# A change to a kernel

A Trainium2 kernel in Tile. Each change is traced through the code before it is run; then its result is given, and at the end why.

## The inputs

From the reference program:

~~~python
D_MODEL = 1024
BATCH = 1
SEQ = 1024
DEPTH = 2
HEAD_DIM = 64
N_HEADS = D_MODEL // HEAD_DIM
HEADS_A = 3 * N_HEADS // 8
HEADS_B = N_HEADS // 4
KV_HEADS_B = HEADS_B // 2
HEADS_C = N_HEADS - HEADS_A - HEADS_B
DILATED_PAIRS = ((128, 1), (512, 4), (2048, 16))
WINDOW_B = 128
MLSTM_CHUNK = 64
CONV_WIDTH = 5
FORGET_BIAS_LO = 3.0
FORGET_BIAS_HI = 6.0
N_BUCKETS = 32
REL_MAX_DIST = 1024
D_FF = -(-8 * D_MODEL // (3 * 256)) * 256
PLE_DIM = 256
EPS = 1e-6
NEG = -1e30
COL_SIZES = (HEADS_A * HEAD_DIM,) * 3 + (HEADS_B * HEAD_DIM, KV_HEADS_B * HEAD_DIM, KV_HEADS_B * HEAD_DIM) + (HEADS_C * HEAD_DIM,) * 4 + (4 * HEADS_C,)
D_IN = sum(COL_SIZES)
kernel_name = "hybrid_dilated_swa_mlstm_encoder"
_drawn_inputs = setup_inputs
def setup_inputs(seed: int = 0) -> dict:
    key = jax.random.key(seed)
    ks = jax.random.split(key, 16)
    f32 = jnp.float32
    def nrm(k, shape, s):
        return jax.random.normal(k, shape, f32) * s
    fb = jnp.linspace(FORGET_BIAS_LO, FORGET_BIAS_HI, HEADS_C, dtype=f32)
    zb = jnp.zeros((HEADS_C,), f32)
    return {
        'x': nrm(ks[0], (BATCH, SEQ, D_MODEL), 1.0),
        'p': nrm(ks[1], (DEPTH, BATCH, SEQ, PLE_DIM), 1.0),
        'rel_bias': nrm(ks[2], (N_BUCKETS, HEADS_A + HEADS_B), 0.2),
        'attn_norm': 1.0 + nrm(ks[3], (DEPTH, D_MODEL), 0.05),
        'w_in': nrm(ks[4], (DEPTH, D_MODEL, D_IN), D_MODEL ** -0.5),
        'qk_conv': nrm(ks[5], (DEPTH, CONV_WIDTH, 2 * HEADS_C * HEAD_DIM), CONV_WIDTH ** -0.5),
        'gate_bias': jnp.concatenate([zb, fb, zb, fb])[None] + nrm(ks[6], (DEPTH, 4 * HEADS_C), 0.1),
        'sink_logits': nrm(ks[7], (DEPTH, HEADS_B), 0.5),
        'mlstm_norm': 1.0 + nrm(ks[8], (DEPTH, HEADS_C * HEAD_DIM), 0.05),
        'w_out': nrm(ks[9], (DEPTH, D_MODEL, D_MODEL), D_MODEL ** -0.5),
        'ffn_norm': 1.0 + nrm(ks[10], (DEPTH, D_MODEL), 0.05),
        'w_up': nrm(ks[11], (DEPTH, D_MODEL, 2 * D_FF), D_MODEL ** -0.5),
        'w_down': nrm(ks[12], (DEPTH, D_FF, D_MODEL), D_FF ** -0.5),
        'ple_proj': nrm(ks[13], (DEPTH, PLE_DIM, D_MODEL), PLE_DIM ** -0.5),
        'ple_gate': nrm(ks[14], (DEPTH, D_MODEL, D_MODEL), D_MODEL ** -0.5),
        'final_norm': 1.0 + nrm(ks[15], (D_MODEL,), 0.05),
    }
def setup_inputs(seed=0):
    import zlib
    import numpy as np
    out = dict(_drawn_inputs(seed))
    spreads = {}
    factors = {'sink_logits': 64.0, 'rel_bias': 2.682}
    for name, (base, spread) in spreads.items():
        noise = np.random.default_rng([zlib.crc32(name.encode()), seed]).standard_normal(out[name].shape)
        drawn = base * np.exp(spread * noise) if base else spread * noise
        out[name] = __import__('jax').numpy.asarray(drawn.astype(out[name].dtype))
    for name, factor in factors.items():
        out[name] = (out[name] * factor).astype(out[name].dtype)
    return out
~~~

## The kernel

This version passes the check below. Parts that the changes do not touch are left out, as marked.

~~~python
import math
from contextlib import ExitStack
import numpy as np
import concourse.bass as bass
import concourse.tile as tile
from concourse import bacc as _bacc
from concourse import mybir
from concourse._compat import with_exitstack
from concourse.bass_utils import run_bass_kernel_spmd
from concourse.masks import make_identity
F32 = mybir.dt.float32
F32R = mybir.dt.float32r
AF = mybir.ActivationFunctionType
OP = mybir.AluOpType
AX = mybir.AxisListType
PSUM = bass.MemoryType.PSUM
DRAM = bass.MemoryType.DRAM
P = 128
S = 1024
D = 1024
DEPTH = 2
HD = 64
HA, HB, HC = 6, 4, 6
DFF = 2816
NFF = DFF // P
PLE = 256
NB = 32
EPS = 1e-6
# ... lines 29 to 35 stand in the diff
NHEAD = 3
NLATE = 1
NIN = 26
def ap_of(base, dims, offset):
    return bass.AP(base.tensor, base.offset + offset, dims)
def mix(*streams):
    live = [[0.0, i, g, rate] for i, (g, rate) in enumerate(streams)]
    now = 0.0
    while live:
        for s in sorted(live, key=lambda e: e[:2]):
            try:
                cost = next(s[2])
# ... lines 48 to 58 left out
    for _ in g:
        pass
class Trunk:
    def __init__(self, ctx, tc, t):
# ... lines 63 to 69 left out
        self.ps = ent(tc.tile_pool(name="ps", bufs=1, space=PSUM))
        self.dram = ent(tc.tile_pool(name="dram", bufs=1, space=DRAM))
        self.att = None
# ... lines 73 to 78 left out
        self.beside = False
# ... lines 80 to 85 left out
    def nm(self, s):
        self.n += 1
        return f"{s}{self.n}"
    def slot(self, s, dt=F32):
        return self.big.tile([P, S], dt, tag="s4", name=self.nm(s))
    def aslot(self, s, dt=F32):
        return self.att.tile([P, S], dt, tag="a4", name=self.nm(s), bufs=7)
    def half(self, s, dt=F32):
        return self.sm.tile([P, 512], dt, tag="s2", name=self.nm(s), bufs=10)
    def bank(self, s, tag="a"):
        return self.ps.tile([P, 512], F32, tag=tag, name=self.nm(s), bufs=6 if tag == "a" else 2)
# ... lines 97 to 100 left out
    def split(self, pair, src, cs=slice(0, 512), eng=None):
        nc = self.nc
        hi, lo = pair
# ... lines 104 to 110 left out
    def load(self, j):
        nc = self.nc
        while self.idma < min(len(self.jobs), self.limit):
# ... lines 114 to 118 left out
            for src in srcs:
                w = self.slot("wr")
                dst = w[:, :n]
                if len(shape) == 2:
                    dst = dst.rearrange("p (f c) -> p f c", f=shape[0])
# ... lines 124 to 137 left out
    def factors(self, j, skip=0):
        nc = self.nc
        self.load(j)
        (a, b), _ = self.raw.pop(j)
        self.isplit = j + 1
        ops = self.hl[j] = []
        lo, hi = slice(0, 512), slice(512, 1024)
        def put(src):
            w = self.slot("wf", F32R)
            ops.append((w[:, lo], w[:, hi]))
            self.split(ops[-1], src)
        for cs in (lo, hi)[skip:]:
# ... lines 150 to 170 left out
    def product(self, hl, rhs, hf, ps, c0=0):
        nc = self.nc
        hi, lo = hl
        n = len(rhs)
        for k, r in enumerate(rhs):
            rh, rl = r[hf]
            ks = slice(c0 + k * P, c0 + k * P + P)
# ... lines 178 to 185 left out
        for hf in halves:
# ... lines 187 to 197 left out
    def setup(self):
        nc, t, c = self.nc, self.t, self.const
        self.ident = c.tile([P, P], F32, name="ident")
        make_identity(nc, self.ident)
        one = self.half("one")[:, 0:P]
# ... lines 203 to 207 left out
    def settings(self):
# ... lines 209 to 213 left out
        nc.vector.tensor_scalar(self.mnorm, self.mnorm, 0.5, None, OP.mult)
        self.gbias = c.tile([64, DEPTH, 2], F32, name="gbias")
        nc.sync.dma_start(self.gbias, t["gbias"])
        self.sink = c.tile([P, DEPTH * HB], F32, name="sink")
        nc.sync.dma_start(self.sink, ap_of(t["sink"], [[0, P], [1, DEPTH * HB]], 0))
        self.nsink = c.tile([P, DEPTH * HB], F32, name="nsink")
        nc.vector.tensor_scalar(self.nsink, self.sink, -1.0, None, OP.mult)
# ... lines 221 to 232 stand in the diff
            nc.sync.dma_start(rb[g * NB : g * NB + NB, g * (HA + HB) : (g + 1) * (HA + HB)], t["rel_bias"])
        nc.sync.dma_start(mk[:n], t["bandmask"])
# ... lines 235 to 250 stand in the diff
        self.yd = self.dram.tile([S, (HA + HC) * HD], F32, name="yd")
        self.sgd = self.dram.tile([3, P, S], F32, name="sgd")
        self.gd = self.dram.tile([NFF, P, S], F32, name="gd")
# ... lines 254 to 260 stand in the diff
        a = acc[k % 2]
        if k < 2:
            nc.scalar.activation(a, xs, AF.Square)
        else:
            sq = self.half("sq")[:, : xs.shape[-1]]
            nc.scalar.activation(sq, xs, AF.Square)
            (nc.gpsimd if k in (2, 4) else nc.vector).tensor_tensor(a, a, sq, OP.add)
    def rsqrt(self, r, v, t, scale):
        nc = self.nc
        nc.scalar.activation(r, v, AF.Ln, scale=scale, bias=self.eps)
        nc.vector.tensor_scalar(t, v, -0.5 * scale, -0.5 * EPS, OP.mult, OP.add)
        nc.scalar.activation(r, r, AF.Exp, scale=-0.5)
        nc.vector.tensor_tensor(t, t, r, OP.mult)
# ... lines 274 to 280 left out
        ps = self.bank("pn")[:, :n]
# ... lines 282 to 291 left out
    def normed(self, x, gi, r, h, hf):
        nc = self.nc
        cs = slice(hf * 512, hf * 512 + 512)
        for k in range(KT):
            y = self.half("ny")
            h[k][hf] = tuple(self.rhs.tile([P, 512], F32R, tag="hl", name=self.nm("h")) for _ in range(2))
            hi, lo = h[k][hf]
            nc.vector.scalar_tensor_tensor(y, x[k][:, cs], self.g[:, gi, k : k + 1], r, OP.mult, OP.mult)
            nc.scalar.copy(hi, y)
            if k % 2:
                nc.gpsimd.tensor_tensor(lo, y, hi.bitcast(F32), OP.subtract)
            else:
                nc.vector.tensor_tensor(lo, y, hi.bitcast(F32), OP.subtract)
    def ev_copy(self, dst, scale=None):
        nc = self.nc
        def f(hf, cs, ps):
            if self.r and self.beside:
                nc.scalar.copy(dst[:, cs], ps)
                nc.gpsimd.tensor_tensor(dst[:, cs], dst[:, cs], self.r[hf], OP.mult)
            elif self.r:
                nc.vector.scalar_tensor_tensor(dst[:, cs], ps, scale or 1.0, self.r[hf], OP.mult, OP.mult)
            elif scale is None:
                nc.scalar.copy(dst[:, cs], ps)
# ... lines 315 to 320 stand in the diff
            if self.r:
# ... lines 322 to 362 stand in the diff
                if 0 <= u < n:
                    r = stages[s](units[u])
# ... lines 365 to 396 stand in the diff
            p, g, T = u
            cost = 0.0
            if g == 0 and T == 0:
# ... lines 400 to 437 stand in the diff
            for b in range(n // P):
                nc.tensor.transpose(pt[:, b * P : b * P + P], pr[:, b * P : b * P + P], self.ident)
            pT = self.half("pT")
            nc.scalar.copy(pT[:, :wide], pt[:, :wide])
            nc.vector.tensor_copy(pT[:, wide:n], pt[:, wide:n])
            st[u] = (pT, wide, us)
            return 109.0 * (n // P)
# ... lines 445 to 451 stand in the diff
                w0 = e * wide
                if g == 0 and T == 7:
                    nc.tensor.matmul(o[0:64], pT[:, w0 : w0 + 64], va[:, 7, e, :], start=True, stop=True)
                    nc.tensor.matmul(o[64:128], pT[:, w0 + 64 : w0 + 128], va[:, 0, e, :], start=True, stop=True)
# ... lines 456 to 464 stand in the diff
            if g == 0 and T < 7:
                nc.sync.dma_start(ud[64 + T * P : 192 + T * P], flat)
# ... lines 467 to 480 stand in the diff
            nc.vector.reciprocal(w[:, 3], u[:, :, 64])
            y = self.half("ya")
            nc.vector.tensor_tensor(y[:, :384].rearrange("p (h d) -> p h d", d=HD), u[:, :, 0:64],
                                    w[:, 3].unsqueeze(2).broadcast_to([P, HA, HD]), OP.mult)
            nc.sync.dma_start(self.yd[T * P : T * P + P, 0:384], y[:, :384])
        last = None
        for T in range(NCH):
            yield 15000.0
            us = []
            for g in range(3):
                ug = self.half("u3")
                nc.sync.dma_start(ug[:, : HA * 66], self.ud[g, T * P : T * P + P])
# ... lines 493 to 499 left out
            nc.scalar.activation(w[:, 0:3], w[:, 0:3], AF.Exp, scale=-1.0)
            us = [u[:, :, 0:65] for u in us]
            for g in range(3):
                nc.vector.tensor_tensor(us[g], us[g], w[:, g].unsqueeze(2).broadcast_to([P, HA, 65]), OP.mult)
            nc.gpsimd.tensor_tensor(us[0], us[0], us[1], OP.add)
            nc.gpsimd.tensor_tensor(us[0], us[0], us[2], OP.add)
            if last:
                join(*last)
            last = T, w, us[0]
# ... lines 509 to 515 stand in the diff
            tile = self.att.tile([P, 3 * n], F32, tag="va", name=self.nm("va"), bufs=2)
            bs = [tile[:, n + i * 768 : n + i * 768 + 768] for i in range(2)]
            for i in range(2):
                self.toeplitz(bs[i].rearrange("p (h w) -> p h w", h=2), 3, HA + 2 * i, 2, 384, 127, P)
            va = tile[:, :n].rearrange("p (t h d) -> p t h d", t=NCH, h=2)
            nc.gpsimd.memset(va[:, :, :, 64:65], 1.0)
            more = self.att.tile([P, 3, S], F32R, tag="va", name=self.nm("qk"), bufs=2)
            room = [more[:, i] for i in range(3)] + [self.aslot("qk", F32R) for _ in range(3)]
            room += [self.slot("qk", F32R) for _ in range(2)]
            kb, qb = z.pop("kb"), [z.pop("qb0"), z.pop("qb1")]
# ... lines 526 to 589 stand in the diff
                pv = po[:, : HB * 65].rearrange("p (h d) -> p h d", d=65)
                nc.vector.tensor_tensor(mb, mb, pv[:, :, 64], OP.add)
                nc.vector.reciprocal(mb, mb)
                y = self.half("yb")
# ... lines 594 to 603 stand in the diff
            for f in range(2):
                nc.tensor.transpose(pt[:, f * P : f * P + P], y[:, f * P : f * P + P], self.ident)
            cs = slice((T % 4) * P, (T % 4) * P + P)
            for f in range(2):
                self.split(yT[6 + f][T // 4], pt[:, f * P : f * P + P], cs)
# ... lines 609 to 615 stand in the diff
            ys = []
            for j in range(4):
                y = self.slot("yr")
                nc.sync.dma_start(y[:, :768], self.yd[(4 * i + j) * P : (4 * i + j) * P + P])
                yc = y[:, 384:768].rearrange("p (h d) -> p h d", d=HD)
                nc.gpsimd.tensor_tensor(yc, yc, self.rc[:, 4 * i + j].unsqueeze(2).broadcast_to([P, HC, HD]), OP.mult)
                ys.append(y)
            for f in range(6):
                if f >= 3:
                    sg = self.half("sg")
                    nc.sync.dma_start(sg, self.sgd[f - 3][:, i * 512 : i * 512 + 512])
                pt = self.bank("pyt")
# ... lines 628 to 635 left out
    def conv(self, li, j, z):
# ... lines 637 to 640 left out
        for i in (0, 1, 3, 4):
            s = i - 2
            lo, hi = max(0, -s), min(S, S - s)
            nc.vector.scalar_tensor_tensor(a[:, lo:hi], z[:, lo + s : hi + s], w[:, i : i + 1], a[:, lo:hi], OP.mult, OP.add)
        for cs in (slice(0, 512), slice(512, 1024)):
# ... lines 646 to 649 left out
    def gates(self, li, ig, fg):
# ... lines 651 to 668 left out
        for r0, st in ((0, 1), (32, -1)):
# ... lines 670 to 699 left out
        for i, q in enumerate((q1, q2)):
            for n in range(2):
# ... lines 702 to 704 left out
                src = ps.rearrange("p (c q d r) -> p c q d r", c=4, q=2, d=2)
# ... lines 706 to 712 left out
    def group_c(self, li, va, q, k):
# ... lines 714 to 716 left out
        st = self.att.tile([P, NCH, 3, 2, 65], F32, tag="va", name=self.nm("cst"), bufs=2)
# ... lines 718 to 727 left out
        def advance(c, d, ke):
# ... lines 729 to 733 left out
            new, old = st[:, n, :, d], st[:, c, :, d]
            nc.vector.tensor_tensor(new, old, self.alt[:, d, :, c : c + 1].broadcast_to([P, 3, 65]), OP.mult)
            pv = pl[:, :390].rearrange("p (a e x) -> p a e x", a=3, e=2)
            for o in range(2):
                hp = slice(o * 64, o * 64 + 64)
# ... lines 739 to 763 left out
        def score(c):
            e = keep["e", c]
            cs = slice(c * P, c * P + P)
            for i in range(2):
                ps = self.bank("pss")
                hp = slice(i * 64, i * 64 + 64)
# ... lines 770 to 776 left out
            for i in range(2):
                ps = self.bank("psi")
                hp = slice(i * 64, i * 64 + 64)
# ... lines 780 to 782 left out
                pv = ps[:, :390].rearrange("p (h d x) -> p h d x", h=3, d=2)
# ... lines 784 to 788 left out
        def weigh(c):
            pt, it = keep.pop(("e", c)), keep.pop(("p", c))
# ... lines 791 to 815 left out
    def plan_all(self):
        t = self.t
        for li in range(DEPTH):
# ... lines 819 to 828 left out
            for _ in SPANS[li == DEPTH - 1][1:]:
                for f in range(KT):
                    self.plan((S,), t["ple_gate"][li, f])
    def mixers(self, li, h, after, yT, x):
        nc = self.nc
        hs = (0, 1)
        z = {}
        def plain(*names, new=self.slot, after=()):
# ... lines 837 to 843 stand in the diff
                    evs.append(self.ev_copy(tls[n], 0.125 if n[0] == "q" else None))
            yield from self.dense(h, hs, *evs, after=after)
            z.update(tls)
        if self.r:
            spare = self.att.tile([P, 4, 512], F32, tag="va", name=self.nm("qk"), bufs=2)
            self.spare = [spare[:, i] for i in range(4)]
        drain(plain(("v", 0), ("q", 0), ("k", 0), new=self.aslot, after=after))
        def project():
            ig, fg = self.slot("ig"), self.slot("fg")
            def evg(hf, cs, ps):
                for dst, p0 in ((ig, 0), (fg, 64)):
                    if self.r:
                        nc.vector.tensor_tensor(dst[0:64, cs], ps[p0 : p0 + 64], self.r[hf][p0 : p0 + 64], OP.mult)
                    else:
                        nc.scalar.copy(dst[0:64, cs], ps[p0 : p0 + 64])
            yield from self.dense(h, hs, evg)
            z["gates"] = (ig, fg)
            del ig, fg
            self.weng = nc.gpsimd
            for p in (1, 2):
                for n in "vqk":
                    yield from plain((n, p), new=self.aslot if p == 2 and n != "v" else self.slot)
            while ("q", 2) in z and ("v", 2) in z:
                yield None
            vc = self.att.tile([P, 3, NCH, 2, 65], F32, tag="va", name=self.nm("vc"), bufs=2)
            nc.gpsimd.memset(vc[:, :, :, :, 64:65], 1.0)
# ... lines 870 to 876 stand in the diff
                self.beside = True
                yield from plain("zc")
                self.beside = False
                out.append(self.conv(li, j, z.pop("zc")))
            z["kc"], z["qc"] = out[:3], out[3:]
            for j in range(3):
                tl = self.slot("sg")
                def evo(hf, cs, ps):
                    if self.r:
                        nc.vector.tensor_tensor(tl[:, cs], ps, self.r[hf], OP.mult)
                        ps = tl[:, cs]
# ... lines 888 to 911 left out
        for _ in range(KT):
            yT.append([tuple(self.rhs.tile([P, 512], F32R, tag="hl", name=self.nm("y")) for _ in range(2)) for _ in range(2)])
        drain(self.turn(li, yT))
        src = self.t["x"] if li == 0 else self.xd
# ... lines 916 to 962 left out
    def layer(self, li, h, after):
        nc, t, tc = self.nc, self.t, self.tc
        yT, x = [], []
        with tc.tile_pool(name=f"att{li}", bufs=1) as self.att:
# ... lines 967 to 975 left out
        with tc.tile_pool(name=f"fs{li}", bufs=2) as self.fs, tc.tile_pool(name=f"ffn{li}", bufs=24) as gp:
            return self.feed(li, x, acc, rt, gp, fill)
    def right(self, x, gi, r, rt, gp=None):
        nc = self.nc
        r = r()
        hf = int(gp is not None)
        cs = slice(hf * 512, hf * 512 + 512)
        h0, h1 = slice(0, 512), slice(512, 1024)
        K2 = KT // 2
        def put(name, src, k, pool=self.rhs, eng=nc.vector):
            hi, lo = (pool.tile([P, 512], F32R, tag="hl", name=self.nm("r")) for _ in range(2))
            nc.scalar.copy(hi, src)
            eng.tensor_tensor(lo, src, hi.bitcast(F32), OP.subtract)
            rt.setdefault(name, []).append((hi, lo))
# ... lines 990 to 1020 left out
        hi, lo = w
        ps = self.bank("pd")
# ... lines 1023 to 1038 left out
        add = lambda out, a, b, op=OP.add: nc.vector.tensor_tensor(out, a, b, op)
# ... lines 1040 to 1049 left out
        ps = self.part(ops[3], rt["t3"])
# ... lines 1051 to 1054 left out
        for hf, (g, t) in enumerate(((g0, u), (g1, v))):
# ... lines 1056 to 1060 left out
        h0, h1 = slice(0, 512), slice(512, 1024)
# ... lines 1062 to 1154 left out
    def feed(self, li, x, acc, rt, gp, fill):
        nc, t = self.nc, self.t
        hs = (0, 1)
        j0, after = self.njob, None
        self.njob += NFF
        self.limit = self.njob
        ps = [self.part(w, rt[n]) for w, n in zip(self.hl[j0], ("b11", "b21"))]
        r = self.rstd(acc)
        heads = [self.head(ps)]
        for f in range(1, 1 + NHEAD):
            ops = []
            for cs in (slice(0, 512), slice(512, 1024)):
                a, hi, lo = (gp.tile([P, 512], dt, tag="hl", name=self.nm("wf")) for dt in (F32, F32R, F32R))
# ... lines 1168 to 1197 left out
        for k in range(PLE // P):
            for hf in hs:
                pr = self.half("pr")
# ... lines 1201 to 1203 left out
        for i in range(4):
            pr = self.half("pr")
# ... lines 1206 to 1209 left out
        for hf in hs:
# ... lines 1211 to 1220 left out
        for c0, c1 in zip(ends, ends[1:]):
# ... lines 1222 to 1255 left out
    def trunk(self, out):
# ... lines 1257 to 1264 left out
        for hf in range(2):
# ... lines 1266 to 1286 left out
        def scale(hf):
# ... lines 1288 to 1299 left out
        after = [[unpin, lambda: split(1)], [], [self.logs], [lambda: scale(0)], [self.settings, self.tables, lambda: scale(1), free], [self.copies]]
        for li in range(DEPTH):
            h, after = self.layer(li, h, after)
            self.r = None
@with_exitstack
def trunk_kernel(ctx, tc, t, out):
    Trunk(ctx, tc, t).trunk(out)
# ... lines 1307 to 1323 stand in the diff
    return np.ascontiguousarray(
        w.reshape(l, kk // P, P, ff // P, P).transpose(0, 3, 2, 1, 4).reshape(l, ff // P, P, kk))
def layout(x, p, rel_bias, attn_norm, w_in, qk_conv, gate_bias, sink_logits, mlstm_norm, w_out, ffn_norm, w_up, w_down,
           ple_proj, ple_gate, final_norm):
    a = lambda v: np.asarray(v, np.float32)
    x, p, w_in, gate_bias = a(x), a(p), a(w_in), a(gate_bias)
    qa, ka, va, qb, kb, vb, qc, kc, vc, oc, gc = np.split(w_in, np.cumsum([384, 384, 384, 256, 128, 128, 384, 384, 384, 384]), axis=2)
    qb = np.concatenate([qb[:, :, h * 64 : h * 64 + 64] for h in (0, 2, 1, 3)], axis=2)
    gw = np.zeros((DEPTH, D, P), np.float32)
    gb = np.zeros((64, DEPTH, 2), np.float32)
    for i, r in enumerate((0, 64, 32, 96)):
# ... lines 1335 to 1337 left out
    col = lambda v: a(v).reshape(-1, KT, P).transpose(2, 0, 1)
    an, fn = col(attn_norm), col(ffn_norm)
    onehot, mask = bucket_table()
    w_out = a(w_out)
    w_out = np.concatenate([w_out[:, 0:384], w_out[:, 640:1024], w_out[:, 384:640]], axis=1)
    return {
# ... lines 1344 to 1346 left out
        "norms": np.ascontiguousarray(np.stack([an[:, 0], fn[:, 0], an[:, 1], fn[:, 1], col(final_norm)[:, 0]], axis=1)),
        "w_in": lay_weight(np.concatenate(
            heads[:3] + [gw] + heads[3:] + [vc, kc, qc, oc, vb, kb, qb], axis=2)),
        "convw": np.ascontiguousarray(a(qk_conv).reshape(DEPTH, 5, 6, P).transpose(3, 0, 2, 1)[:, :, [3, 4, 5, 0, 1, 2]]),
        "gbias": gb,
        "sink": a(sink_logits),
        "mnorm": np.ascontiguousarray(a(mlstm_norm).reshape(DEPTH, 3, P).transpose(2, 0, 1)),
        "w_out": lay_weight(w_out),
        "w_up": lay_weight(a(w_up)),
        "w_down": a(w_down).reshape(DEPTH, NFF, P, D),
# ... lines 1357 to 1363 stand in the diff
    arrays = layout(**inputs)
    nc = _bacc.Bacc("TRN2", target_bir_lowering=False, num_devices=1)
    t = {k: nc.dram_tensor(k, v.shape, mybir.dt.from_np(v.dtype), kind="ExternalInput").ap() for k, v in arrays.items()}
    out = nc.dram_tensor("out_0_dram", (KT, P, S), F32, kind="ExternalOutput").ap()
# ... lines 1368 to 1370 left out
    y = np.asarray(r.results[0]["out_0_dram"])
    return np.ascontiguousarray(y.reshape(D, S).T).reshape(1, S, D)
~~~

## The check

Each version is built for the chip and then run in the instruction-level simulator with its race detector on. The run must end, and the outputs must be finite and agree with the reference within bounds. A version can fail by a data race, a semaphore race, a deadlock, NaN or inf, wrong values, a read of memory that it has not written, or a refusal by the build. The simulator fills memory that was never written with NaN and refuses most reads of bytes that still belong to an earlier tile. Tile gives a tile its slot at its first write; tiles of one tag take their slots in the order in which the code first writes them, while other ready work may be reordered; a deadlock over slots is found when the kernel is built. The race detector takes semaphore waits and drains, with what follows from them, as order. Queue order serves between TensorE's matmuls and transposes, except in the row-tile case below; on another engine it does not order a compute instruction's write after an earlier compute instruction's read, whatever the distance. It also counts as data races, when nothing orders them, two engines on one PSUM bank and 32-partition quadrant, reads included; two matmuls from different row tiles of one tiling mode into one bank and quadrant; and two Pool instructions in which different Q7 cores both read or both write the same 16 partitions, the cores being counted from each operand's start partition. A wait on an engine's compute instruction covers its earlier compute instructions. Most reads of SBUF or PSUM bytes last written under another tensor's name are refused, padding included.

## Change 1, to the kernel above

~~~diff
--- before.py
+++ after.py
@@ -29,7 +29,8 @@
 NEG = -1e30
 KT = D // P
 NCH = S // P
-GROUPS = ((64, 1, 1), (64, 4, 1), (128, 8, 2), (128, 1, 1))
+VW = 768
+PL1 = 256
 NDOWN = 10
 DEEP = 3
 SPANS = ((0, 512, 1024), (0, 512, 768, 1024))
@@ -221,12 +222,12 @@
     def tables(self):
         nc, t = self.nc, self.t
         n = 4 * (HA + HB)
-        self.vecd = self.dram.tile([4, HA + HB, 512], F32, name="vecd")
-        self.vrep = self.dram.tile([4, HA + HB, P, 512], F32, name="vrep")
-        tb = self.att.tile([P, 3, 512], F32, tag="va", name=self.nm("tb"), bufs=2)
-        rb, oh, mk = (tb[:, i] for i in range(3))
+        self.vecd = self.dram.tile([4, HA + HB, VW], F32, name="vecd")
+        self.vrep = self.dram.tile([4, HA + HB, P, VW], F32, name="vrep")
+        tb = self.att.tile([P, 2 * VW + 128], F32, tag="va", name=self.nm("tb"), bufs=2)
+        oh, mk, rb = tb[:, 0:VW], tb[:, VW : 2 * VW], tb[:, 2 * VW :]
         tr = self.aslot("tr", F32R)
-        ohr, rbr = tr[:, 0:512], tr[:, 512:]
+        ohr, rbr = tr[:, 0:VW], tr[:, VW:]
         nc.sync.dma_start(oh, t["onehot"])
         nc.gpsimd.memset(rb[:, :n], 0.0)
         for g in range(4):
@@ -235,16 +236,19 @@
         nc.gpsimd.tensor_copy(ohr, oh)
         nc.vector.tensor_copy(rbr[:, :n], rb[:, :n])
         nc.vector.tensor_tensor(rbr[:, n : 2 * n], rb[:, :n], rbr[:, :n].bitcast(F32), OP.subtract)
-        ps = self.bank("pv")
-        for i in range(2):
-            nc.tensor.matmul(ps[:n], rbr[:, i * n : i * n + n], ohr, start=i == 0, stop=i == 1)
-        nc.vector.tensor_tensor(mk[:n], ps[:n], mk[:n], OP.add)
+        for c0, c1 in ((0, 512), (512, VW)):
+            ps = self.bank("pv")[:n, : c1 - c0]
+            for i in range(2):
+                nc.tensor.matmul(ps, rbr[:, i * n : i * n + n], ohr[:, c0:c1], start=i == 0, stop=i == 1)
+            nc.vector.tensor_tensor(mk[:n, c0:c1], ps, mk[:n, c0:c1], OP.add)
         nc.sync.dma_start(self.vecd.rearrange("g h c -> (g h) c"), mk[:n])
     def copies(self):
         nc = self.nc
         for g in range(4):
             h0, nh = (HA, HB) if g == 3 else (0, HA)
-            nc.sync.dma_start(self.vrep[g, h0 : h0 + nh], ap_of(self.vecd, [[512, nh], [0, P], [1, 512]], (g * (HA + HB) + h0) * 512))
+            w = (512, VW, 256, 512)[g]
+            nc.sync.dma_start(self.vrep[g, h0 : h0 + nh, :, 0:w],
+                              ap_of(self.vecd, [[VW, nh], [0, P], [1, w]], (g * (HA + HB) + h0) * VW))
     def scratch(self):
         self.xd = self.dram.tile([KT, P, S], F32, name="xd")
         self.ud = self.dram.tile([3, S, HA * 66], F32, name="ud")
@@ -254,7 +258,7 @@
         self.md = self.dram.tile([64, S], F32, name="md")
         self.ad = self.dram.tile([64, NCH], F32, name="ad")
     def toeplitz(self, dst, g, h0, nh, width, shift, rows):
-        src = ap_of(self.vrep, [[511, rows], [P * 512, nh], [1, width]], (g * (HA + HB) + h0) * P * 512 + shift)
+        src = ap_of(self.vrep, [[VW - 1, rows], [P * VW, nh], [1, width]], (g * (HA + HB) + h0) * P * VW + shift)
         self.nc.sync.dma_start(dst, src)
     def squares(self, acc, xs, k):
         nc = self.nc
@@ -315,6 +319,8 @@
             else:
                 nc.scalar.activation(dst[:, cs], ps, AF.Copy, scale=scale)
         return f
+    def residues(self, tl, hf):
+        return tl.rearrange("p (r n) -> p r n", r=8)[:, :, hf * 64 : hf * 64 + 64]
     def ev_parts(self, n, tls):
         def f(hf, cs, ps):
             s = 0.125 if n == "q" else 1.0
@@ -322,41 +328,42 @@
                 y = self.spare.pop() if self.spare else self.half("qk")
                 self.nc.vector.scalar_tensor_tensor(y, ps, s, self.r[hf], OP.mult, OP.mult)
                 ps, s = y, 1.0
-            self.parts(n, tls, cs, ps, s)
+            if n == "q" and hf == 0:
+                self.nc.gpsimd.memset(tls[2][64:128].bitcast(F32), 0.0)
+                self.nc.gpsimd.memset(tls[3][0:64].bitcast(F32), 0.0)
+            if n == "q":
+                self.parts(n, [tl[:, cs] for tl in tls], ps, s)
+            else:
+                self.parts(n, [self.residues(tl, hf) for tl in tls], ps.rearrange("p (n r) -> p r n", r=8), s)
         return f
-    def parts(self, n, tls, cs, src, s=1.0):
+    def parts(self, n, tls, src, s=1.0):
         nc = self.nc
         heads = (slice(0, 64), slice(64, 128))
         for e, own in enumerate(heads):
             other = heads[1 - e]
-            nc.scalar.activation(tls[e][own, cs], src[own], AF.Copy, scale=s)
-            hi = tls[e][own, cs].bitcast(F32)
-            lo = tls[2][own, cs] if n == "q" else tls[e][other, cs]
+            nc.scalar.activation(tls[e][own], src[own], AF.Copy, scale=s)
+            hi = tls[e][own].bitcast(F32)
+            lo = tls[2 + e if len(tls) == 4 else 2][own] if n == "q" else tls[e][other]
             if s == 1.0:
                 nc.vector.tensor_tensor(lo, src[own], hi, OP.subtract)
             else:
                 nc.vector.scalar_tensor_tensor(lo, src[own], s, hi, OP.mult, OP.subtract)
             if n == "q":
-                nc.scalar.activation(tls[e][other, cs], src[own], AF.Copy, scale=s)
-    def tokens(self, tl, g, T):
-        if g == 0:
-            return tl[:, T * P : T * P + P]
-        if g == 1:
-            return tl.rearrange("p (n r) -> p r n", r=4)[:, T // 2, (T % 2) * P : (T % 2) * P + P]
-        return tl.rearrange("p (n r) -> p r n", r=8)[:, T, :]
-    def values(self, vt, g, dst):
+                nc.scalar.activation(tls[e][other], src[own], AF.Copy, scale=s)
+    def values(self, tiles, dst):
         nc = self.nc
         for i in range(2):
             ps = self.bank("pvt")
             for j in range(4):
-                nc.tensor.transpose(ps[:, j * P : j * P + P], self.tokens(vt, g, 4 * i + j), self.ident)
+                nc.tensor.transpose(ps[:, j * P : j * P + P], tiles[4 * i + j], self.ident)
             src = ps.rearrange("p (t h d) -> p t h d", t=4, h=2)
             if i:
                 nc.scalar.copy(dst[:, 4:8, :, 0:64], src)
             else:
                 nc.vector.tensor_copy(dst[:, 0:4, :, 0:64], src)
-    def pipe(self, units, stages, lag):
+    def pipe(self, units, stages, lag, joined=()):
         n = len(units)
+        cost = 0.0
         for i in range(n + lag[-1]):
             for s in range(len(stages) - 1, -1, -1):
                 u = i - lag[s]
@@ -365,32 +372,39 @@
                     while r is None:
                         yield None
                         r = stages[s](units[u])
-                    yield r
+                    cost += r
+                if cost and s not in joined:
+                    yield cost
+                    cost = 0.0
     def group_a(self, z):
         nc = self.nc
         units = [(p, g, T) for p in range(3) for g in range(3) for T in range(NCH)]
         st = {}
         def begin(p):
-            va = self.att.tile([P, 3, NCH, 2, 65], F32, tag="va", name=self.nm("va"), bufs=2)
-            nc.gpsimd.memset(va[:, :, :, :, 64:65], 1.0)
+            va = self.att.tile([P, 3 * NCH * 2 * 65], F32, tag="va", name=self.nm("va"), bufs=2)
+            n = NCH * 2 * 65
+            vs = [va[:, i * n : i * n + n].rearrange("p (t h d) -> p t h d", t=NCH, h=2) for i in range(2)]
+            for v in vs:
+                nc.gpsimd.memset(v[:, :, :, 64:65], 1.0)
             vt = z.pop(("v", p))
-            for g in range(3):
-                self.values(vt, g, va[:, g])
+            self.values([vt[:, T * P : T * P + P] for T in range(NCH)], vs[0])
+            self.values([vt[:, T::8] for T in range(NCH)], vs[1])
             del vt
-            b0, b1 = self.aslot("b"), self.aslot("b")
+            b0, b1 = self.aslot("b"), va[:, 2 * n : 2 * n + 768]
             self.toeplitz(b0[:, 0:512].rearrange("p (h w) -> p h w", h=2), 0, 2 * p, 2, 256, 191, P)
             bw = b0[:, 512:768].rearrange("p (h w) -> p h w", h=2)
             self.toeplitz(bw[0:64], 0, 2 * p, 2, P, 191, 64)
             self.toeplitz(bw[64:128], 0, 2 * p, 2, P, 255, 64)
-            self.toeplitz(b0[:, 768:1024].rearrange("p (h w) -> p h w", h=2), 2, 2 * p, 2, P, 255, P)
-            self.toeplitz(b1[:, :768].rearrange("p (h w) -> p h w", h=2), 1, 2 * p, 2, 384, 127, P)
-            st["b", p], st["v", p] = (b0, b1), va
+            self.toeplitz(b0[:, 768:1024].rearrange("p (h w) -> p h w", h=2), 2, 2 * p, 2, P, 127, P)
+            for i in range(3):
+                self.toeplitz(b1.rearrange("p (h i w) -> p h i w", h=2, i=3)[:, :, i], 1, 2 * p, 2, P, i * PL1 + 127, P)
+            st["b", p], st["v", p] = (b0, b1), vs
         def bias(p, g, T, e):
             b0, b1 = st["b", p]
             if g == 0:
                 return b0[:, 512 + e * P : 640 + e * P] if T == 7 else b0[:, e * 256 : e * 256 + 256]
             if g == 1:
-                o = e * 384 + (0 if T % 2 else P)
+                o = e * 384 + (0 if T >= 4 else P)
                 return b1[:, o : o + 256]
             return b0[:, 768 + e * P : 896 + e * P]
         def score(u):
@@ -400,38 +414,41 @@
                 if ("k", p) not in z:
                     return None
                 begin(p)
-                cost = 2600.0
+                cost = 2000.0
             q, k = z["q", p], z["k", p]
             us = self.sm.tile([P, 2, 66], F32, tag="us", name=self.nm("us"), bufs=6)
             wide = P if g == 2 or (g == 0 and T == 7) else 256
             pss = [self.bank("psc") for _ in range(2)]
             for i in range(2):
                 for e in range(2):
-                    hp = slice(e * 64, e * 64 + 64) if i else slice(0, P)
-                    qt, kt = q[2 if i else e][hp], k[e][hp]
+                    qt, kt = q[2 * i + e], k[e].rearrange("p (r n) -> p r n", r=8)
                     o = pss[e][:, :wide]
                     fl = dict(start=i == 0, stop=i == 1)
                     if g == 0 and T == 7:
-                        nc.tensor.matmul(o[0:64], qt[:, 960:1024], kt[:, 896:1024], **fl)
-                        nc.tensor.matmul(o[64:128], qt[:, 0:64].bitcast(F32), kt[:, 0:128].bitcast(F32), **fl)
+                        nc.tensor.matmul(o[0:64], qt[:, 960:1024], kt[:, :, 112:128], **fl)
+                        nc.tensor.matmul(o[64:128], qt[:, 0:64].bitcast(F32), kt[:, :, 0:16].bitcast(F32), **fl)
                     elif g == 0:
-                        nc.tensor.matmul(o, qt[:, 64 + T * P : 192 + T * P], kt[:, T * P : T * P + 256], **fl)
+                        nc.tensor.matmul(o, qt[:, 64 + T * P : 192 + T * P], kt[:, :, 16 * T : 16 * T + 32], **fl)
                     elif g == 1:
-                        keys = kt.rearrange("p (n r) -> p r n", r=4)[:, T // 2, :]
-                        nc.tensor.matmul(o, self.tokens(qt, 1, T), keys, **fl)
+                        nc.tensor.matmul(o, qt[:, T::8], kt[:, T % 4 :: 4], **fl)
                     else:
-                        nc.tensor.matmul(o, self.tokens(qt, 2, T), self.tokens(kt, 2, T), **fl)
+                        nc.tensor.matmul(o, qt[:, T::8], kt[:, T], **fl)
             pr = self.half("pr")
             for e in range(2):
                 w = slice(e * wide, e * wide + wide)
                 nm = us[:, e, 65:66]
-                nc.vector.tensor_tensor_reduce(pr[:, w], pss[e][:, :wide], bias(p, g, T, e), -1.0, 3e38, OP.add, OP.min, nm)
+                o, s, b = pr[:, w], pss[e][:, :wide], bias(p, g, T, e)
+                if g == 0:
+                    s = s.rearrange("p (r m) -> p m r", r=8)
+                    o, b = (x.rearrange("p (m r) -> p m r", r=8) for x in (o, b))
+                nc.vector.tensor_tensor_reduce(o, s, b, -1.0, 3e38, OP.add, OP.min, nm)
                 nc.scalar.activation(pr[:, w], pr[:, w], AF.Exp, bias=nm, scale=-1.0)
             st[u] = (pr, wide, us)
             if g == 2 and T == NCH - 1:
                 z.pop(("q", p)), z.pop(("k", p)), st.pop(("b", p))
-            return cost + 3.4 * wide
+            return cost + 4 * max(120.0 * wide / 256, 107.0)
         def flip(u):
+            p, g, T = u
             pr, wide, us = st[u]
             pt = self.bank("ppt")
             n = 2 * wide
@@ -445,7 +462,7 @@
         def weigh(u):
             p, g, T = u
             pT, wide, us = st.pop(u)
-            va = st["v", p][:, g]
+            va = st["v", p][min(g, 1)]
             po = self.bank("po")
             for e in range(2):
                 o = po[:, e * 65 : e * 65 + 65]
@@ -456,9 +473,9 @@
                 elif g == 2:
                     nc.tensor.matmul(o, pT[:, w0 : w0 + P], va[:, T, e, :], start=True, stop=True)
                 else:
-                    t0 = T if g == 0 else (T // 2) * 2
+                    t0, t1 = (T, T + 1) if g == 0 else (T % 4, T % 4 + 4)
                     nc.tensor.matmul(o, pT[:, w0 : w0 + P], va[:, t0, e, :], start=True, stop=False)
-                    nc.tensor.matmul(o, pT[:, w0 + P : w0 + 256], va[:, t0 + 1, e, :], start=False, stop=True)
+                    nc.tensor.matmul(o, pT[:, w0 + P : w0 + 256], va[:, t1, e, :], start=False, stop=True)
             nc.vector.tensor_copy(us[:, :, 0:65], po[:, :130].rearrange("p (e d) -> p e d", e=2))
             flat = us.rearrange("p e d -> p (e d)")
             ud = self.ud[g][:, p * 132 : p * 132 + 132]
@@ -467,14 +484,12 @@
             elif g == 0:
                 nc.sync.dma_start(ud[960:1024], flat[0:64])
                 nc.sync.dma_start(ud[0:64], flat[64:128])
-            elif g == 1:
-                nc.sync.dma_start(ud.rearrange("(n r) c -> r n c", r=4)[T // 2, (T % 2) * P : (T % 2) * P + P], flat)
             else:
                 nc.sync.dma_start(ud.rearrange("(n r) c -> r n c", r=8)[T], flat)
             if g == 2 and T == NCH - 1:
                 st.pop(("v", p))
             return 213.0 * 2 * (wide // P)
-        yield from self.pipe(units, (score, flip, weigh), (0, 2, 4))
+        yield from self.pipe(units, (score, flip, weigh), (0, 2, 4), (2,))
     def combine_a(self):
         nc = self.nc
         def join(T, w, u):
@@ -509,7 +524,7 @@
         join(*last)
     def group_b(self, li, z, yT):
         nc = self.nc
-        units = [(T, h) for T in range(NCH) for h in range(HB)]
+        units = [(T, j) for T in range(NCH) for j in range(2)]
         st = {}
         def begin():
             n = NCH * 2 * 65
@@ -526,64 +541,76 @@
             st["k"], st["q"] = room[:2], [room[2:5], room[5:8]]
             for hf in range(2):
                 cs = slice(hf * 512, hf * 512 + 512)
-                self.parts("k", st["k"], cs, kb[:, cs])
+                half = lambda tls: [tl[:, cs] for tl in tls]
+                self.parts("k", half(st["k"]), kb[:, cs])
                 for a, tls in zip(qb, st["q"]):
-                    self.parts("q", tls, cs, a[:, cs])
-            self.values(z.pop("vb"), 0, va)
+                    self.parts("q", half(tls), a[:, cs])
+            vb = z.pop("vb")
+            self.values([vb[:, T * P : T * P + P] for T in range(NCH)], va)
+            del vb
             st["b"], st["v"] = bs, va
         def span(T):
             t0 = max(T - 1, 0)
             return t0, min(T + 2, NCH) - t0
         def score(u):
-            T, h = u
+            T, j = u
             if u == (0, 0):
                 if "qb1" not in z:
                     return None
                 begin()
-            if h == 0:
+            if j == 0:
                 st["m", T] = self.sm.tile([P, HB], F32, tag="mb", name=self.nm("mb"), bufs=4)
-            nm = st["m", T][:, h : h + 1]
-            t0, nt = span(T)
-            hp = slice((h // 2) * 64, (h // 2) * 64 + 64)
-            n = nt * P
-            ps = self.bank("psc")
-            q, k = st["q"][h % 2], st["k"][h // 2]
-            ts, ks = slice(T * P, T * P + P), slice(t0 * P, t0 * P + n)
-            nc.tensor.matmul(ps[:, :n], q[h // 2][:, ts], k[:, ks], start=True, stop=False)
-            nc.tensor.matmul(ps[:, :n], q[2][hp, ts], k[hp, ks], start=False, stop=True)
-            o = (h % 2) * 384 + (P if T == 0 else 0)
-            pr = self.half("pr")
-            nc.vector.tensor_tensor_reduce(pr[:, :n], ps[:, :n], st["b"][h // 2][:, o : o + n], -1.0,
-                                           self.nsink[:, li * HB + h : li * HB + h + 1], OP.add, OP.min, nm)
-            nc.scalar.activation(pr[:, :n], pr[:, :n], AF.Exp, bias=nm, scale=-1.0)
-            st[u] = pr
-            return 107.0 * nt
-        def flip(u):
-            T, h = u
             t0, nt = span(T)
             n = nt * P
-            pr = st[u]
-            pt = self.bank("ppt")
-            for b in range(nt):
-                nc.tensor.transpose(pt[:, b * P : b * P + P], pr[:, b * P : b * P + P], self.ident)
-            pT = self.half("pT")
-            if h % 2:
-                nc.scalar.copy(pT[:, :n], pt[:, :n])
-            else:
-                nc.vector.tensor_copy(pT[:, :n], pt[:, :n])
-            st[u] = pT
-            return 109.0 * nt
+            pss = [self.bank("psc")[:, :n] for _ in range(2)]
+            q, k = st["q"][j], st["k"]
+            ts, ks = slice(T * P, T * P + P), slice(t0 * P, t0 * P + n)
+            for e in range(2):
+                nc.tensor.matmul(pss[e], q[e][:, ts], k[e][:, ks], start=True, stop=False)
+            for e, hp in enumerate((slice(0, 64), slice(64, 128))):
+                nc.tensor.matmul(pss[e], q[2][hp, ts], k[e][hp, ks], start=False, stop=True)
+            o = j * 384 + (P if T == 0 else 0)
+            prs = []
+            for e in range(2):
+                h = 2 * e + j
+                nm = st["m", T][:, h : h + 1]
+                pr = self.half("pr")
+                nc.vector.tensor_tensor_reduce(pr[:, :n], pss[e], st["b"][e][:, o : o + n], -1.0,
+                                               self.nsink[:, li * HB + h : li * HB + h + 1], OP.add, OP.min, nm)
+                nc.scalar.activation(pr[:, :n], pr[:, :n], AF.Exp, bias=nm, scale=-1.0)
+                prs.append(pr)
+            st[u] = prs
+            return 180.0 * nt + 280.0
+        def flip(u):
+            T, j = u
+            t0, nt = span(T)
+            n = nt * P
+            pTs = []
+            for e, pr in enumerate(st[u]):
+                pt = self.bank("ppt")
+                for b in range(nt):
+                    nc.tensor.transpose(pt[:, b * P : b * P + P], pr[:, b * P : b * P + P], self.ident)
+                pT = self.half("pT")
+                if e:
+                    nc.scalar.copy(pT[:, :n], pt[:, :n])
+                else:
+                    nc.vector.tensor_copy(pT[:, :n], pt[:, :n])
+                pTs.append(pT)
+            st[u] = pTs
+            return 218.0 * nt
         def weigh(u):
-            T, h = u
+            T, j = u
             t0, nt = span(T)
-            pT = st.pop(u)
-            if h == 0:
+            pTs = st.pop(u)
+            if j == 0:
                 st["o", T] = self.bank("po")
             po = st["o", T]
-            o = po[:, h * 65 : h * 65 + 65]
-            for b in range(nt):
-                nc.tensor.matmul(o, pT[:, b * P : b * P + P], st["v"][:, t0 + b, h // 2, :], start=b == 0, stop=b == nt - 1)
-            if h == HB - 1:
+            for e, pT in enumerate(pTs):
+                h = 2 * e + j
+                o = po[:, h * 65 : h * 65 + 65]
+                for b in range(nt):
+                    nc.tensor.matmul(o, pT[:, b * P : b * P + P], st["v"][:, t0 + b, e, :], start=b == 0, stop=b == nt - 1)
+            if j == 1:
                 mb = st.pop(("m", T))
                 nc.vector.tensor_tensor(mb, mb, self.sink[:, li * HB : li * HB + HB], OP.add)
                 nc.scalar.activation(mb, mb, AF.Exp)
@@ -594,10 +621,10 @@
                 nc.vector.tensor_tensor(y[:, :256].rearrange("p (h d) -> p h d", d=HD), pv[:, :, 0:64],
                                         mb.unsqueeze(2).broadcast_to([P, HB, HD]), OP.mult)
                 st["y", T] = y
-            return 213.0 * nt
+            return 426.0 * nt
         def turn(u):
-            T, h = u
-            if h < HB - 1:
+            T, j = u
+            if j == 0:
                 return 0.0
             y = st.pop(("y", T))
             pt = self.bank("pyt")
@@ -609,7 +636,7 @@
             if T == NCH // 2 - 1:
                 z["y0"] = True
             return 218.0
-        yield from self.pipe(units, (score, flip, weigh, turn), (0, 2, 4, 7))
+        yield from self.pipe(units, (score, flip, weigh, turn), (0, 1, 2, 4), (2,))
     def turn(self, li, yT):
         nc = self.nc
         for i in range(2):
@@ -837,7 +864,7 @@
             evs, tls = [], {}
             for n in names:
                 if n[0] in ("q", "k") and len(n) == 2 and n != "kb":
-                    tls[n] = [new("z", F32R) for _ in range(3 if n[0] == "q" else 2)]
+                    tls[n] = [new("z", F32R) for _ in range(4 if n[0] == "q" else 2)]
                     evs.append(self.ev_parts(n[0], tls[n]))
                 else:
                     tls[n] = new("z")
@@ -870,7 +897,9 @@
             for j in range(3):
                 yield from plain("vt")
                 yield 650.0
-                self.values(z.pop("vt"), 0, vc[:, j])
+                vt = z.pop("vt")
+                self.values([vt[:, T * P : T * P + P] for T in range(NCH)], vc[:, j])
+                del vt
             z["vc"] = vc
             out = []
             for j in range(6):
@@ -1307,17 +1336,24 @@
 def bucket_table():
     half_b = NB // 2
     exact = half_b // 2
-    onehot = np.zeros((4, NB, 512), np.float32)
-    mask = np.full((4, 512), NEG, np.float32)
-    for g, (half, dil, step) in enumerate(GROUPS):
-        for rel in range(-255, 256):
-            if abs(rel) > half or rel % step:
-                continue
-            n = abs(rel * dil)
-            large = exact + int(np.float32(np.log(np.float32(max(n, 1)) / np.float32(exact))) / math.log(1024 / exact) * (half_b - exact))
-            b = (half_b if rel > 0 else 0) + (n if n < exact else min(large, half_b - 1))
-            onehot[g, b, rel + 255] = 1.0
-            mask[g, rel + 255] = 0.0
+    onehot = np.zeros((4, NB, VW), np.float32)
+    mask = np.full((4, VW), NEG, np.float32)
+    def put(g, col, rel, half, dil):
+        if abs(rel) > half:
+            return
+        n = abs(rel * dil)
+        large = exact + int(np.float32(np.log(np.float32(max(n, 1)) / np.float32(exact))) / math.log(1024 / exact) * (half_b - exact))
+        b = (half_b if rel > 0 else 0) + (n if n < exact else min(large, half_b - 1))
+        onehot[g, b, col] = 1.0
+        mask[g, col] = 0.0
+    for x in range(-127, 128):
+        for d in range(-1, 2):
+            put(1, (d + 1) * PL1 + x + 127, 2 * x + d, 64, 4)
+        if x % 2 == 0:
+            put(2, x + 127, x, 128, 8)
+    for rel in range(-255, 256):
+        put(0, rel + 255, rel, 64, 1)
+        put(3, rel + 255, rel, 128, 1)
     return onehot, mask
 def lay_weight(w):
     l, kk, ff = w.shape
@@ -1357,7 +1393,7 @@
         "w_last": lay_weight(a(w_down)[:, 2 * NDOWN * P :]),
         "ple_proj": lay_weight(a(ple_proj)),
         "ple_gate": lay_weight(a(ple_gate)),
-        "onehot": onehot.reshape(4 * NB, 512),
+        "onehot": onehot.reshape(4 * NB, VW),
         "bandmask": np.repeat(mask, HA + HB, axis=0),
     }
 def kernel(**inputs):
~~~

### Trace

**Step 1, the hunks.**
- Constants: `GROUPS` goes; `VW = 768` and `PL1 = 256` come.
- `tables`: `vecd` and `vrep` are 768 wide; `tb` is [128, 1664] under tag "va"; `tr` (tag "a4") splits 768/256; the matmul runs in two column ranges.
- `copies`: widths 512, 768, 256, 512.
- `toeplitz`: row step 767.
- `ev_parts`/`parts`: q gets four tiles with two Pool memsets; k is stored by residue mod 8.
- `values` takes eight slices. `pipe` joins costs.
- `group_a`: two value layouts, `b1` inside `va`, new slices for scores and weights, g=1 stored like g=2.
- `group_b`: units hold two heads, lags 0,1,2,4.
- `mixers`: four q tiles. `bucket_table`: new columns. `layout`: 768.

**Step 2, tables.** `oh` is columns 0:768, `mk` 768:1536, `rb` 1536:1664. n = 40, so `rb[:, :40]` is memset and then filled. `rbr` has 256 columns and uses 80. The matmul outputs are [40,512] and [40,256], each at most one 2 KiB bank. `bandmask` is [40,768], `onehot` [128,768], matching their destinations. `tb` takes 1664 floats against 3120 for the largest "va" tile. Nothing is read here before its write.

**Step 3, are unwritten `vrep` columns read?** `toeplitz` reads column `shift + w - row`.
- g=0: 191+255 = 446 at most, 64 at least; the 64-row form reaches 255+127 = 382. Width 512.
- g=1: plane i covers 256i to 256i+254, last 766. Width 768.
- g=2: 0 to 254. Width 256.
- g=3: 127+383 = 510. Width 512.

Each lies inside the written `0:w`, and the heads are 0..5 or 6..9 as `copies` writes them.

**Step 4, residue layout of k.** For hf=1, `ps.rearrange("p (n r) -> p r n", r=8)` is [.,8,64] and goes to `[:, :, 64:128]`. Token 512+8n+r lands at residue r, index 64+n. hf=0 fills 0:64. Both halves of each tile are covered by the `own` and `other` writes.

**Step 5, the low part of q.** Is `q[2+e]` wholly written? `tls[2][0:64]` takes e=0's low part and `tls[3][64:128]` e=1's. The opposite halves are memset over all 1024 columns at hf 0. The product is then q_lo·k_hi + 0·k_lo, the former K=64 term. The zeros are written through `.bitcast(F32)` and read as float32r; zero is exact. Whether a builder check objects to that writer's dtype, the Trainium skill does not say. Group B still passes three tiles, so `len(tls) == 4` is false and `tls[2]` is used.

**Step 6, g=0 scores.** T=0: keys `kt[:, :, 0:32]`, 8·32 = 256 outputs ordered (r m). The Vector read uses "(r m) -> p m r", output and bias "(m r) -> p m r"; `pr` is in token order. T=6: indices 96:128, tokens 768..1023. T=7: `112:128` and `0:16`, 128 columns each, m=16. Weights use `vs[0]` with T and T+1, token tiles. The orders agree.

**Step 7, g=1.** Query residue T; keys `kt[:, T % 4 :: 4]` are residues T%4 and T%4+4. T=1: distance over 4 is 2(n-m)+0 and 2(n-m)+1; bias offset P selects planes 1 and 2, d=0 and 1. T=5: residues 1 and 5, d=-1 and 0, offset 0 selects planes 0 and 1. `put(1, (d + 1) * PL1 + x + 127, 2 * x + d, 64, 4)` has the same sign. `vs[1]` is `vt[:, T::8]`, weighted with T%4 and T%4+4. Output rows `"(n r) c -> r n c", r=8)[T]` are those queries.

**Step 8, g=2.** Shift 127, width 128 gives x = n-m; even x only, dilation 8: distance 16 per pair step, as before.

**Step 9, `va`.** n = 1040; `b1` is 2080:2848 of 3120. The three toeplitz loads fill [2 heads][3 planes][128], read at `e*384 + 0` or `+128`, width 256. The last read ends at 768, inside.

**Step 10, group B.** Head h = 2e+j: formerly q tile h%2, half h//2; now j and e. Bias `b[e]` at j·384 is the same. T=0: nt=2, n=256, offset +P. T=3: 384. T=7: t0=6, 256. Do the K=64 matmuls race? They start at rows 0 and 64 but write `pss[0]` and `pss[1]`, two banks; TensorE matmuls complete in program order according to the Trainium skill's TensorE page. In `po`, groups run one after another over disjoint 65-column ranges, so clearing bits harms none. `mb` columns j and 2+j are all written before `j == 1` is weighed.

**Step 11, group B space.** At flip the halves live are two `pr`, two `pT` and a `yb`: five of ten. Banks per trip: `pyt`, `po`, two `ppt`, two `psc`. Only `po` outlives a trip, and it ends at the next weigh, before new flips, so its wait can be met. Partner streams' halves are left out.

**Step 12, "a4" slots, bufs=7.** First drain: v 1 + q 4 + k 2 = 7. `del vt` precedes `b0`, giving 4+2+1 = 7; formerly 3+2+2 = 7. For p=2: 6 plus one `b0` = 7. The open place is `tr` in `tables`, run from the `after` list at index 4. If v and q were live, that would be 5+1 = 6 with k's tiles unwritten; if both k tiles were already written too it would be 8, and `tr` would wait for v, whose transposes need "a" banks ordered after `tables`' "pv". The place where `dense` calls `after` is left out, so this is a risk, not a finding. The q tiles of p=1 add one "s4" slot; that pool's size is left out too.

**Step 13, Pool memsets at partition 64.** Their cores count from 64. Would an earlier Pool write by other cores to the same partitions be unordered? `tr` is written by Pool and then read by matmuls; its release waits for those, which waited for Pool. That chain orders a memset that takes `tr`'s slot.

**Step 14, weighing.** Layout, bias, value and store indices agree for every group. The riskiest new access is the strided g=0 read of `pss`, closed by the paired rearranges in step 6. What remains is the slot question around `tr` (a deadlock at the build) and the zero writer's dtype. Neither is established by printed lines, so the forecast is a pass.

Verdict before the run: it passes the check (chance of passing: 66 in 100).

### Result

The version passed the check. It also gave the right result on a Trainium2 chip.

## Why change 1 passed

A near version was refused by the build:

~~~text
AssertionError: matmul: the stationary operand (lhsT) lowers to [[1024, 128], [128, 8], [1, 16]], which must be a [K, M] pattern with exactly one free dimension (got 3 dims including the partition dim); slice or rearrange lhsT so its free dims merge (the compiler back end: "RHS AP can only have one free dimension")
  line 378, in pipe: r = stages[s](units[u])
  line 425, in score: begin(p)
  line 398, in begin: self.values([by[:, :, 16 * T : 16 * T + 16] for T in range(NCH)], vs[0])
  line 365, in values: nc.tensor.transpose(ps[:, j * P : j * P + P], tiles[4 * i + j], self.ident)
~~~

From that version to this one (the hunks that bear on the fault; 9 others are left out):

~~~diff
--- before.py
+++ after.py
@@ -395,14 +388,12 @@
                 nc.gpsimd.memset(v[:, :, :, 64:65], 1.0)
             vt = z.pop(("v", p))
-            by = vt.rearrange("p (r n) -> p r n", r=8)
-            self.values([by[:, :, 16 * T : 16 * T + 16] for T in range(NCH)], vs[0])
-            self.values([by[:, T] for T in range(NCH)], vs[1])
-            del vt, by
+            self.values([vt[:, T * P : T * P + P] for T in range(NCH)], vs[0])
+            self.values([vt[:, T::8] for T in range(NCH)], vs[1])
+            del vt
             b0, b1 = self.aslot("b"), va[:, 2 * n : 2 * n + 768]
-            for e in range(2):
-                self.planes(b0[:, e * 256 : e * 256 + 256], 2 * p + e, 16, 32, 0)
-                t7 = b0[:, 512 + e * P : 640 + e * P]
-                self.planes(t7[0:64], 2 * p + e, 8, 16, 0)
-                self.planes(t7[64:128], 2 * p + e, 8, 16, 8)
+            self.toeplitz(b0[:, 0:512].rearrange("p (h w) -> p h w", h=2), 0, 2 * p, 2, 256, 191, P)
+            bw = b0[:, 512:768].rearrange("p (h w) -> p h w", h=2)
+            self.toeplitz(bw[0:64], 0, 2 * p, 2, P, 191, 64)
+            self.toeplitz(bw[64:128], 0, 2 * p, 2, P, 255, 64)
             self.toeplitz(b0[:, 768:1024].rearrange("p (h w) -> p h w", h=2), 2, 2 * p, 2, P, 127, P)
             for i in range(3):
@@ -431,21 +422,25 @@
             for i in range(2):
                 for e in range(2):
-                    qt, kt = (t.rearrange("p (r n) -> p r n", r=8) for t in (q[2 * i + e], k[e]))
+                    qt, kt = q[2 * i + e], k[e].rearrange("p (r n) -> p r n", r=8)
                     o = pss[e][:, :wide]
                     fl = dict(start=i == 0, stop=i == 1)
                     if g == 0 and T == 7:
-                        nc.tensor.matmul(o[0:64], qt[:, :, 120:128], kt[:, :, 112:128], **fl)
-                        nc.tensor.matmul(o[64:128], qt[:, :, 0:8].bitcast(F32), kt[:, :, 0:16].bitcast(F32), **fl)
+                        nc.tensor.matmul(o[0:64], qt[:, 960:1024], kt[:, :, 112:128], **fl)
+                        nc.tensor.matmul(o[64:128], qt[:, 0:64].bitcast(F32), kt[:, :, 0:16].bitcast(F32), **fl)
                     elif g == 0:
-                        nc.tensor.matmul(o, qt[:, :, 8 + 16 * T : 24 + 16 * T], kt[:, :, 16 * T : 16 * T + 32], **fl)
+                        nc.tensor.matmul(o, qt[:, 64 + T * P : 192 + T * P], kt[:, :, 16 * T : 16 * T + 32], **fl)
                     elif g == 1:
-                        nc.tensor.matmul(o, qt[:, T], kt[:, T % 4 :: 4], **fl)
+                        nc.tensor.matmul(o, qt[:, T::8], kt[:, T % 4 :: 4], **fl)
                     else:
-                        nc.tensor.matmul(o, qt[:, T], kt[:, T], **fl)
+                        nc.tensor.matmul(o, qt[:, T::8], kt[:, T], **fl)
             pr = self.half("pr")
             for e in range(2):
                 w = slice(e * wide, e * wide + wide)
                 nm = us[:, e, 65:66]
-                nc.vector.tensor_tensor_reduce(pr[:, w], pss[e][:, :wide], bias(p, g, T, e), -1.0, 3e38, OP.add, OP.min, nm)
+                o, s, b = pr[:, w], pss[e][:, :wide], bias(p, g, T, e)
+                if g == 0:
+                    s = s.rearrange("p (r m) -> p m r", r=8)
+                    o, b = (x.rearrange("p (m r) -> p m r", r=8) for x in (o, b))
+                nc.vector.tensor_tensor_reduce(o, s, b, -1.0, 3e38, OP.add, OP.min, nm)
                 nc.scalar.activation(pr[:, w], pr[:, w], AF.Exp, bias=nm, scale=-1.0)
             st[u] = (pr, wide, us)
@@ -459,9 +454,5 @@
             n = 2 * wide
             for b in range(n // P):
-                if g == 0 and T < 7:
-                    src = pr.rearrange("p (e r b m) -> p e b r m", e=2, r=8, b=2)[:, b // 2, b % 2]
-                else:
-                    src = pr[:, b * P : b * P + P]
-                nc.tensor.transpose(pt[:, b * P : b * P + P], src, self.ident)
+                nc.tensor.transpose(pt[:, b * P : b * P + P], pr[:, b * P : b * P + P], self.ident)
             pT = self.half("pT")
             nc.scalar.copy(pT[:, :wide], pt[:, :wide])
~~~

Keeping k by residue leaves some TensorE operands with two free dims, and the operand that is loaded as weights may have only one. The message states that rule: `lhsT` must be "a [K, M] pattern with exactly one free dimension".

The near version stored v by residue, so 128 consecutive tokens became `by[:, :, 16 * T : 16 * T + 16]`. That lowers to `[[1024, 128], [128, 8], [1, 16]]`, whose free dims cannot merge, and `nc.tensor.transpose` takes its data as the stationary operand.

Here v stays in token order: `vt[:, T * P : T * P + P]` has step 1 and `vt[:, T::8]` has step 8, each with count 128 in one free dim.

Later places of the near version also have two free dims that cannot merge and were not reached (not run): `qt[:, :, 8 + 16 * T : 24 + 16 * T]`, `qt[:, :, 120:128]` and `qt[:, :, 0:8]` as the first operand of `matmul`, and the transposed `src` in `flip`. Now q is token-ordered, and the Vector read `s.rearrange("p (r m) -> p m r", r=8)` puts the scores in token order, so `flip` takes plain 128-column slices of `pr`. Only k, the moving operand, keeps two free dims, for example `kt[:, :, 16 * T : 16 * T + 32]`; the build accepted that.

The trace in hindsight. Steps 6 and 7 carry the forecast for the values: key order, bias planes and value tiles agree when recounted. Neither asks whether `qt[:, T::8]` or `vt[:, T::8]` is legal as a stationary operand, the kind of question on which the near version fell (the passing kernel's `tokens` already gave such single-step slices); step 14 names the right strided read, but only for its order.

Step 13 checks only `tr` among earlier Pool writers; the "s4" slots of the q tiles for p=1 are not examined. Steps 11 and 12 rest partly on left-out lines: partner streams, where `dense` runs `after`, and the "s4" pool size. The pass settles that `tr` causes no slot deadlock and that the zeros written through `.bitcast(F32)` are accepted.

To carry over. When a change reorders a tensor's layout, write out the free dims of every slice used as `lhsT` or as transpose data: they must merge into one, while this kernel's moving operand was accepted with two.
